# A change to a kernel

A Trainium2 kernel in raw Bass. Each change is traced through the code before it is run; then its result is given, and at the end why.

## The inputs

From the reference program:

~~~python
D_MODEL = 1024
BATCH = 1
SEQ = 1024
DEPTH = 1
GRID_W = 64
CTX_LEN = 256
HEAD_DIM = 64
W_SC = D_MODEL // 4
W_NA = D_MODEL // 2
NA_HEADS = W_NA // HEAD_DIM
W_CF = D_MODEL // 4
D_MIX = W_SC + W_NA + W_CF
SC_K = 3
CF_K = 31
NA_ROWS = 8
NA_COLS = 16
NORM_EPS = 1e-6
LN_EPS = 1e-5
PROJ_SIZES = [W_SC] * 4 + [W_NA] * 4 + [W_CF] * 3
PROJ_SPLITS = [int(s) for s in np.cumsum(PROJ_SIZES)[:-1]]
D_PROJ = int(sum(PROJ_SIZES))
_first_inputs = first_inputs
_narrow_inputs = first_inputs
A_HEADS = 4
A_HEAD_DIM = 64
A_WIDTH = A_HEADS * A_HEAD_DIM
IDX_HEADS = 4
IDX_DIM = 64
TOPK_MAX = 256
B_GROUPS = 4
B_WIDTH = 256
B_GROUP_DIM = B_WIDTH // B_GROUPS
CHUNK = 128
C_HEADS = 4
C_HEAD_DIM = 32
C_V_DIM = 2 * C_HEAD_DIM
C_WIDTH = C_HEADS * C_V_DIM
N_BRANCH = 3
D_FF = 4 * D_MODEL
Q_BLOCK = 128
EPS = 1e-6
NEG = -1e30
N_IN = sum(IN_SIZES)
_first_inputs_2 = second_inputs
_narrow_inputs_2 = second_inputs
BRANCH_WIDTH = 512
ATTN_HEADS = 8
ATTN_KV_HEADS = 2
WINDOW = 128
def setup_inputs(seed=0):
    out = dict(first_inputs(seed))
    for name, value in second_inputs(seed + 1).items():
        if name != "x":
            out[name + "_2"] = value
    for name, value in third_inputs(seed + 2).items():
        if name != "x":
            out[name + "_3"] = value
    return out
def setup_inputs(seed=0):
    import zlib
    import numpy as np
    out = dict(_drawn_inputs(seed))
    spreads = {}
    factors = {'ctx': 8.0, 'c_ctx': 8.0, 'diff_lambda_2': 26.744, 'attn_sinks_3': 6.074, 'ssd_D_3': 7.962}
    for name, (base, spread) in spreads.items():
        noise = np.random.default_rng([zlib.crc32(name.encode()), seed]).standard_normal(out[name].shape)
        drawn = base * np.exp(spread * noise) if base else spread * noise
        out[name] = __import__('jax').numpy.asarray(drawn.astype(out[name].dtype))
    for name, factor in factors.items():
        out[name] = (out[name] * factor).astype(out[name].dtype)
    return out
~~~

## The kernel

This version passes the check below. Parts that the changes do not touch are left out, as marked.

~~~python
from contextlib import ExitStack
from itertools import chain
import numpy as np
import concourse.bass as bass
from concourse import mybir
ALU = mybir.AluOpType
ACT = mybir.ActivationFunctionType
F32 = mybir.dt.float32
BF16 = mybir.dt.bfloat16
I32 = mybir.dt.int32
F32R = mybir.dt.float32r
AX = mybir.AxisListType.X
NEG = -1.0e30
D = 1024
S = 1024
NT = 8
KT = 8
class Lane:
    def __init__(self, e, sem, passed, chunks=None):
        self.e, self.sem, self.passed, self.chunks = e, sem, passed, chunks
        self.n, self.prev = 0, None
    def wait_ge(self, sem, value):
        if self.passed.get(sem.num, 0) < value:
            self.e.wait_ge(sem, value)
            self.passed[sem.num] = value
    def own(self):
        if self.prev is not None:
            self.wait_ge(*self.prev)
# ... lines 29 to 31 left out
    def step(self):
        self.n += 1
        self.prev = (self.sem, self.n)
        return self.sem, 1
    def give(self, sig):
        sig.n += 1
        self.prev = (sig.sem, sig.n)
        return sig.sem, 1
# ... lines 40 to 45 left out
        self.prev = u.free
# ... lines 47 to 53 left out
    def at(self, k):
        return self.sem, self.base + k
# ... lines 56 to 68 left out
        self.before, self.free = (bank.s_free, bank.uses - 1), (bank.s_free, bank.uses)
# ... lines 70 to 74 left out
        self.banks, self.at = list(banks), 0
# ... lines 76 to 78 left out
        self.at = (i + 1) % len(self.banks)
# ... lines 80 to 82 left out
        self.slot, self.buf, self.w, self.src, self.there, self.before = slot, buf, view, src, there, before
# ... lines 84 to 87 left out
        self.before = [b for i in slots for b in p.slast[i]]
        self.there = [p.expect(f"slot_{i}") for i in slots]
        use, free = p.closes + 2 * len(p.announced), max([b.closed for b in self.before])
        self.at = max(p.chunks[-1].at if p.chunks else 0, min(use, max(free + 1, use - 3)))
        p.nsplit += len(slots)
        self.count, self.done, self.closed = p.nsplit, None, None
# ... lines 94 to 104 left out
class Prog:
# ... lines 106 to 110 left out
        engines = {"T": nc.tensor, "V": nc.vector, "A": nc.scalar, "G": nc.gpsimd}
# ... lines 112 to 115 left out
        self.lanes = [{k: Lane(e, None if k == "T" else self.sem(f"{names[k]}_{strand}"), passed[k], chunks[k])
                       for k, e in engines.items()} for strand in ("first", "second", "third")]
# ... lines 118 to 122 left out
    def sig(self, name):
        old = self.signals.get(name)
        self.signals[name] = Signal(self.sem(name), old.n if old else 0)
        return self.signals[name]
# ... lines 127 to 131 left out
    def sb(self, ctx, shape, dt=F32):
        self.n += 1
        place = -(-self.nc.sbuf_base // 32) * 32
        buf = ctx.enter_context(self.nc.sbuf_tensor(f"t{self.n}", shape, dt))
        self.places[buf.name] = place
        return buf
    def rounded(self, buf, shape, skip=0, dt=F32R):
        self.n += 1
        return self.nc.alloc_sbuf_tensor_at(f"t{self.n}", shape, dt, offset=self.places[buf.name] + skip)
# ... lines 141 to 145 left out
    def weight(self, src, kt, cols):
# ... lines 147 to 243 left out
def mm(T, out, pairs, start=True, stop=True):
# ... lines 245 to 277 left out
def rest(n):
    for _ in range(n):
        yield
def pe_section_T(p, s, T, name, src, cols, ready, hT=None, kt=KT, w=None):
# ... lines 282 to 299 left out
def pe_section_N(p, s, T, name, src, cols, ready, kt=KT, w=None):
# ... lines 301 to 315 left out
def pe_split_T(p, s, T, name, src, cols, ready, h=None):
    h = h or p.h
    for c in range((cols + 127) // 128):
        n = min(128, cols - c * 128)
        w = p.chunk(src[:, c * 128:c * 128 + n], KT, n)
        for q in range(2):
            u = s.U[name, c, q] = p.g.next()
            T.wait_ge(*u.before)
            T.wait_ge(*p.s_wlow.at(w.count))
# ... lines 325 to 336 left out
def pe_split_N(p, s, T, name, src, cols, ready, h=None):
    h, w = h or p.h, p.chunk(src, KT, cols)
    for t in range(NT):
        u = s.U[name, t] = p.g.next()
        T.wait_ge(*u.before)
        T.wait_ge(*p.s_wlow.at(w.count))
# ... lines 343 to 367 left out
def pool_splits(p, G):
    for c in due(p, G):
        n = c.size()
        for q, i in enumerate(c.slots):
            G.wait_ge(*p.s_whigh.at(c.count - len(c.slots) + q + 1))
# ... lines 373 to 385 left out
def on_split_N(p, s, name, L, empty, splits=None):
    for t in range(NT):
        yield from rest(KT // 2 - 1)
# ... lines 389 to 392 left out
def on_section_T(s, name, cols, empty):
    for c in range((cols + 127) // 128):
        for h in range(2):
            yield from rest(KT - 1)
            empty(c, h, s.U[name, c, h])
            yield
def on_section_N(s, name, empty):
    for t in range(NT):
        yield from rest(KT // 2 - 1)
# ... lines 402 to 407 left out
class Norm:
    def __init__(self, p, name, n, x, ready, junk, bufs, dest, g=None, last_g=None, loaded=(), wait=(), pair=False,
# ... lines 410 to 412 left out
        self.g, self.last_g, self.loaded, self.wait, self.pair = g, last_g, loaded, wait, pair
        self.after = after
        self.steps = 5 if last_g is not None else 3
        self.U, self.K = {}, {}
        of = "context" if after is not None else "norm"
        self.s_sq2, self.s_root2, self.s_scaled = [p.sig(f"{of}_{x}") for x in ("squares", "root", "scaled")]
        if last_g is not None:
            self.s_sq1, self.s_root1, self.s_x = p.sig("last_squares"), p.sig("last_root"), p.sig("last_scaled")
        if pair:
            self.s_high = p.sig("norm_high")
# ... lines 423 to 439 left out
def dve_norm(N, t, k, p, V):
    v, x = V.e, N.x[:, t, :]
    if N.last_g is not None and k == 1:
# ... lines 443 to 445 left out
    if k == N.steps - 2:
# ... lines 447 to 451 left out
        elif N.after is not None:
            V.wait_ge(*N.after.U[N.after.n - 2 + t, 1].full)
        if N.g is None:
# ... lines 455 to 466 left out
def act_norm(N, t, k, p, A):
    a, x = A.e, N.x[:, t, :]
    if N.last_g is not None and k == 0:
# ... lines 470 to 472 left out
        a.activation(N.junk, x, ACT.Square, accum_out=p.sm[:, t:t + 1]).then_inc(*A.give(N.s_sq1))
    if k == N.steps - 3:
        if N.last_g is not None:
# ... lines 476 to 480 left out
        a.activation(N.junk, x, ACT.Square, accum_out=p.sm[:, 8 + t:9 + t]).then_inc(*A.give(N.s_sq2))
# ... lines 482 to 488 left out
def pool_norm(N, t, k, p, G):
    if N.last_g is not None and k == 0:
# ... lines 491 to 501 left out
class Branches:
    def __init__(self, p, order, kt, cols, gate_src, weight_src, outs):
# ... lines 504 to 506 left out
        self.s_high, self.s_rest, self.s_parts = p.sig("branch_high"), p.sig("first_branch_rest"), p.sig("branch_parts")
# ... lines 508 to 513 left out
    def sum(self, p, m, bufs):
# ... lines 515 to 517 left out
        self.s_gate, self.s_sum = p.sig("gate"), p.sig("branch_added")
# ... lines 519 to 523 left out
    def sum_split(self, p, mlow, mhigh):
        self.mlow, self.mhigh = mlow, mhigh
        self.s_mhigh, self.s_mparts = p.sig("sum_high"), p.sig("sum_parts")
# ... lines 527 to 538 left out
def rest_of_gates(gates):
    yield from rest(len(gates) * 2 * KT)
# ... lines 541 to 555 left out
def pool_gates(p, G, gates):
    for g in gates:
        for h in range(2):
            yield from rest(KT - 1)
# ... lines 560 to 567 left out
def pe_products(p, B, T):
    def rows(i, w, ks):
        ch, br, h, c = B.pieces[i]
        n, hs, u = B.order.index(br), slice(h * 512, h * 512 + 512), B.U[i]
# ... lines 572 to 576 left out
    for i, (ch, br, h, c) in enumerate(B.pieces):
        if (h, c) == (0, 0):
            w = p.chunk(B.weight_src(br, ch), B.kt, B.cols)
        if i == 0:
            T.wait_ge(*p.s_wlow.at(w.count))
# ... lines 582 to 585 left out
        elif i >= 4:
            B.U[i] = p.g.next()
            T.wait_ge(*B.U[i].before)
            T.wait_ge(*p.s_wlow.at(w.count))
# ... lines 590 to 595 left out
def dve_products(p, B, V, split_sum):
# ... lines 597 to 602 left out
    def sum_left(i):
        if split_sum and i in B.whole:
            V.wait_ge(*B.s_mhigh.at(B.whole.index(i) + 1))
# ... lines 606 to 649 left out
def sp_products(p, B, SP, beside):
    n, per = len(B.bufs), 2 * B.cols // 128
    for i, (ch, br, h, c) in enumerate(B.pieces):
        j = (B.order.index(br) * 8 + ch * (B.cols // 128) + c) * 2 + h
# ... lines 654 to 668 left out
    off, at = {}, 0
# ... lines 670 to 675 left out
    at, m = p.off[name]
# ... lines 677 to 679 left out
def block1(p):
    with ExitStack() as c1:
        s = Stage()
        s.qT, s.kT = [p.sb(c1, [128, 4, S]) for _ in range(2)]
        s.vv, s.gg = [p.sb(c1, [128, NT, 512]) for _ in range(2)]
        s.aT, s.cT = [p.sb(c1, [128, 2, S]) for _ in range(2)]
# ... lines 686 to 703 left out
def modulate(p, s, c2):
# ... lines 705 to 710 left out
    s.s_silu, s.s_csb, s.s_ab = p.sig("silu_c"), p.sig("c_over_columns"), p.sig("scale_and_shift")
# ... lines 712 to 720 left out
def pe_modulate(p, s, T):
    T.wait_ge(*p.t_const)
    cs2 = s.cs[:, :].rearrange("p (w k) -> p k w", w=2)
    for i in range(8):
        s.N.round(i, pe_norm, p, T)
        w = p.weight(p.a["w_ada"][0, :, i * 256:i * 256 + 256], KT, 256)
# ... lines 727 to 745 left out
def dve_modulate(p, s, V):
# ... lines 747 to 750 left out
    v.tensor_copy(s.csb[:, :, :], s.cs[:, 0:8].unsqueeze(2).broadcast_to([128, 8, 128])).then_inc(*V.give(s.s_csb))
# ... lines 752 to 762 left out
    bv = vec(p, "b_ada")[:, 0:16].unsqueeze(2).broadcast_to([128, 16, 2])
# ... lines 764 to 777 left out
def act_modulate(p, s, A):
# ... lines 779 to 793 left out
    for w, x in ((0, p.hT), (1, s.hcT)):
        for k in range(1, KT, 2):
            a.activation(x[:, k, :], x[:, k, :], ACT.Identity, scale=s.ab[:, 2 * w, k:k + 1],
                         bias=s.ab[:, 2 * w + 1, k:k + 1]).then_inc(*A.step())
# ... lines 798 to 817 left out
def pe_project1(p, s, T):
# ... lines 819 to 821 left out
    for ch in range(2):
        w = p.weight(win[:, 1536 + ch * 256:1792 + ch * 256], KT, 256)
# ... lines 824 to 830 left out
    for ch in range(2):
        w = p.weight(win[:, 2048 + ch * 256:2304 + ch * 256], KT, 256)
# ... lines 833 to 864 left out
def act_project1(p, s, A):
    a = A.e
    for ch in range(2):
        for c in range(2):
            u = s.U[f"q{ch}", c, 0]
            A.wait_ge(*u.full)
            a.activation(half(s.qT, ch * 2 + c, 0), u.x[:, :], ACT.Copy, scale=0.125).then_inc(*A.free(u))
# ... lines 872 to 900 left out
def mix1(p, s, c2):
# ... lines 902 to 908 left out
    s.s_max, s.s_osb = p.sig("row_max"), p.sig("attention_out")
    s.s_conv, s.s_free = p.sig("short_conv_done"), p.sig("gate_used")
    s.s_taps, s.s_act, s.s_cf = p.sig("taps_done"), p.sig("conformer_squares"), p.sig("conformer_silu")
# ... lines 912 to 934 left out
def pe_attention1(p, s, T):
# ... lines 936 to 939 left out
    for n in range(64):
# ... lines 941 to 943 left out
        P, PT = s.pb[n % 2], s.pt[n % 2]
# ... lines 945 to 947 left out
        turn(p, T, ua, [P[:, b * 128:b * 128 + 128] for b in range(4)]).then_inc(*T.fill(ua))
        ub = s.U["turn_b", n] = p.g.next()
        T.wait_ge(*ub.before)
        ins = turn(p, T, ub, [P[:, nw + b * 128:nw + b * 128 + 128] for b in range(2)])
        if nw > 512:
            ins = T.e.transpose(ub.x[0:64, 256:384], P[:, 512:576], p.ident[:, :])
# ... lines 954 to 959 left out
        cols = slice(h * 64, h * 64 + 64)
# ... lines 961 to 978 left out
def dve_scores1(p, s, V, n):
# ... lines 980 to 987 left out
    bias = s.tb[:, h, slot:slot + nw // 64, :].rearrange("p s c -> p (s c)")
    v.tensor_tensor(x[:, 0:nw], x[:, 0:nw], bias, ALU.add).then_inc(*V.step())
# ... lines 990 to 1032 left out
def act_scores1(p, s, A, n):
# ... lines 1034 to 1040 left out
    A.e.activation(s.pb[n % 2][:, 0:nw + 256], u.x[:, 0:nw + 256], ACT.Exp, bias=s.mx[:, n % 16:n % 16 + 1],
                   accum_out=s.sums[:, n % 16:n % 16 + 1]).then_inc(*A.free(u))
# ... lines 1043 to 1071 left out
def pe_gates1(p, s, T):
    for ch in range(4):
        w = p.weight(p.a["w_ada"][0, :, 2 * D + ch * 256:2 * D + ch * 256 + 256], KT, 256)
# ... lines 1075 to 1084 left out
def pe_branches1(p, s, T):
# ... lines 1086 to 1095 left out
    yield from both(rest(60), gates(), 1.0)
# ... lines 1097 to 1107 left out
def dve_branches1(p, s, V):
# ... lines 1109 to 1111 left out
    for ch in range(4):
        yield from rest(KT // 2 - 1)
# ... lines 1114 to 1125 left out
    for c in range(2):
        v.tensor_scalar(aT[:, c, :], u_[:, c, :], w[:, 1, c:c + 1], None, ALU.mult).then_inc(*V.step())
        V.own()
        v.scalar_tensor_tensor(aT[:, c, 1:S], u_[:, c, 0:S - 1], w[:, 0, c:c + 1], aT[:, c, 1:S],
                               ALU.mult, ALU.add).then_inc(*V.step())
        V.own()
        v.scalar_tensor_tensor(aT[:, c, 0:S - 1], u_[:, c, 1:S], w[:, 2, c:c + 1], aT[:, c, 0:S - 1],
# ... lines 1133 to 1144 left out
    def taps():
        V.own()
        for c in range(2):
# ... lines 1148 to 1150 left out
            for k in range(31):
# ... lines 1152 to 1154 left out
                lo, hi = max(0, -sh), min(S, S - sh)
# ... lines 1156 to 1187 left out
def act_branches1(p, s, A):
    a, u_ = A.e, s.t1024
    yield from rest(4 * (KT // 2))
# ... lines 1191 to 1210 left out
    yield from both(rest(60), gates(), 1.0)
    for h in range(2):
# ... lines 1213 to 1219 left out
        for c in range(2):
            x = half(s.cT, c, h)
            a.activation(x, x, ACT.Silu, scale=vec(p, "ln_cf_g")[:, c:c + 1],
                         bias=vec(p, "ln_cf_b")[:, c:c + 1]).then_inc(*(A.give(s.s_cf) if c else A.step()))
        yield
    yield from on_section_T(s, "cg", 256, gate(ACT.Silu, lambda c, h: [s.K["cg", 0, h]] if c else []))
class AddOut:
    def __init__(self, p, operands, wh, src, begin, t_x, gate=None):
        self.src, self.begin, self.t_x, self.gate = src, begin, t_x, gate
        self.operands = [(m, p.rounded(m, m.shape), hi) for m, hi in operands]
        self.pairs = [(hi[:, k, :], lo[:, k, :]) for m, lo, hi in self.operands for k in range(m.shape[1])]
        self.ahead = [p.weight(src[:, ch * 256:ch * 256 + 256], KT, 256) for ch in range(4)]
        self.lows = [p.rounded(w.buf, [128, KT, 256]) for w in self.ahead]
        self.highs = [*wh, wh[0], p.rounded(self.ahead[0].buf, [128, KT, 256])]
        self.U, self.K = {}, {}
        self.s_whigh, self.s_w = p.sig("out_weight_high"), p.sig("out_weight_parts")
        self.s_thigh, self.s_tile = p.sig("out_tile_high"), p.sig("out_tile_parts")
PASSES = ((0,), (1,), (2, 3))
def pe_add_out(p, o, T, after):
    T.all_of(o.begin)
    for chs in PASSES:
        for t in range(NT):
            ts = slice(t * 128, t * 128 + 128)
# ... lines 1243 to 1256 left out
def dve_add_out(p, o, V, after):
    v = V.e
    def weight(ch):
# ... lines 1260 to 1262 left out
    def tile(t):
        ts = slice(t * 128, t * 128 + 128)
# ... lines 1265 to 1269 left out
    weight(0)
# ... lines 1271 to 1273 left out
    for chs in PASSES:
        for t in range(NT):
            for ch in chs:
                if ch == 0:
                    if t + 2 < NT:
                        tile(t + 2)
                    if t == 3:
                        weight(1)
                elif ch == 1 and t < 2:
                    weight(2 + t)
# ... lines 1284 to 1286 left out
                if o.gate is None:
# ... lines 1288 to 1300 left out
def act_add_out(p, o, A, after):
    a = A.e
    def weight(ch):
# ... lines 1304 to 1307 left out
    def tile(t):
        ts = slice(t * 128, t * 128 + 128)
# ... lines 1310 to 1313 left out
    weight(0)
    tile(0)
    tile(1)
    for t in range(2, NT):
        tile(t)
        if t == 5:
            weight(1)
    weight(2)
    weight(3)
    for t in range(NT):
        after(t)
def out1(p, s, c2):
# ... lines 1326 to 1331 left out
    high = [p.rounded(s.gg, [128, 2, S]), p.rounded(s.vv, [128, 4, S]), p.rounded(s.gg, [128, 2, S], 8 * S)]
    o = AddOut(p, list(zip((s.aT, s.qT, s.cT), high)), (w0, p.rounded(p.hT, [128, KT, 256])), p.a["w_out"][0],
               s.begin, t_x, (s.gate, s.tmp))
    t_spill = [p.expect(f"x{t}") for t in range(NT)]
    p.h = (tiled(p.rounded(p.hT, [128, KT, S])), p.rounded(p.xt, [128, NT, KT, 128]).rearrange("p t k c -> p k t c"))
# ... lines 1337 to 1369 left out
BATCHES = ((2, 3, 4), (5, 6, 7))
# ... lines 1371 to 1386 left out
def block2(p, th):
# ... lines 1388 to 1391 left out
    with ExitStack() as c1:
        s.aqT, s.iqT, s.cqT, s.ckT, s.ybT = [p.sb(c1, [128, 2, S]) for _ in range(5)]
# ... lines 1394 to 1400 left out
    p.hh, p.hl = p.rounded(p.hT, [128, KT, S]), p.sb(p.ctx, [128, KT, S], F32R)
    return mlp(p, mT, s.begin)
def mix2(p, s, c2):
# ... lines 1404 to 1406 left out
    s.kiT = p.sb(c2, [128, S])
    s.rb = [p.sb(c2, [128, 512]) for _ in range(2)]
    select_buffers(p, s, c2)
    s.P1 = [p.sb(c2, [128, S]) for _ in range(2)]
    P2 = p.sb(c2, [128, 2, S])
# ... lines 1412 to 1430 left out
    B.parts(*([[y[:, k, :] for k in range(2)] for y in ys] for ys in (
        (s.aqT, s.ybT, s.cqT), [p.rounded(y, [128, 2, S]) for y in (s.aqT, s.ybT, s.cqT)],
        [p.rounded(y, [128, 2, S]) for y in (s.iqT, P2, s.ckT)])))
    s.s_ws, s.s_lam = p.sig("sgu_weights_masked"), p.sig("lambda_exp")
    s.s_kroot, s.s_knormed = p.sig("key_roots"), p.sig("keys_normed")
    s.s_p, s.s_sq, s.s_out = p.sig("difference"), p.sig("root_of_squares"), p.sig("attention_out")
    s.s_vroot, s.s_vnormed, s.s_sgu = p.sig("gate_roots"), p.sig("gate_normed"), p.sig("gated_units")
    one, two, three_ = p.lanes
    pe_mix2(p, s, one["T"], two["T"], three_["T"])
    for br in (1, 2):
        p.announce(B.weight_src(br, 0), 2, 512)
    dve_mix2(p, s, one["V"], two["V"], three_["V"])
    act_mix2(p, s, one["A"], two["A"], three_["A"])
    pool_mix2(p, s, one["G"], two["G"], three_["G"])
    sp_mix2(p, s, p.sp)
def finish_branches2(p, s):
    B, one = s.B, p.lanes[0]
    p.g = Ring([*p.pg, p.po])
    B.sum(p, p.xt, [b[:, :] for b in s.gs + s.rb])
# ... lines 1450 to 1454 left out
def pe_turn_weights(p, s, T, key, P, nblk):
    s.parts[key] = []
    for g in range(0, nblk, 4):
# ... lines 1458 to 1460 left out
        turn(p, T, u, [P[:, (g + b) * 128:(g + b) * 128 + 128] for b in range(m)]).then_inc(*T.fill(u))
# ... lines 1462 to 1470 left out
def pe_times_values(p, s, T, key, po, out, values, last):
    g, n = 0, len(s.parts[key])
    for j, (i, m, u) in enumerate(s.parts[key]):
        T.wait_ge(*u.free)
        PT = s.pt[i % len(s.pt)]
# ... lines 1476 to 1486 left out
    th, win, flags = s.th, s.win, set()
# ... lines 1488 to 1504 left out
def selected(flags, n):
    if n % 4 == 0 and n >= 8:
        yield from until(flags, ("index", n // 4))
def picking(batch, flags):
    yield from rest(2 + 31 * len(batch))
    for i in batch:
        yield from rest(2)
        flags.add(("index", i))
        yield
def index_units(batch):
    return [(i, k0, min(512, (i + 1) * 128 - k0), h) for i in batch for k0 in range(0, (i + 1) * 128, 512)
            for h in range(4)]
def pe_index2(p, s, T, flags):
    T.wait_ge(*s.U["iq", 1, 1].free)
    T.wait_ge(*s.U["kt", 1].free)
    for batch in BATCHES:
        for i, k0, m, h in index_units(batch):
            hp = 64 * (h % 2)
            u = s.U["index", i, k0, h] = p.g.next()
            T.wait_ge(*u.before)
            mm(T, u.x[:, 0:m], [(s.iqT[hp:hp + 64, h // 2, i * 128:i * 128 + 128], s.kiT[hp:hp + 64, k0:k0 + m])]
               ).then_inc(*T.fill(u))
            yield
        yield from picking(batch, flags)
# ... lines 1529 to 1569 left out
def pe_filler2(p, s, T, flags):
    th, win = s.th, s.win
    yield from pe_split_N(p, s, T, "sv", win[:, 1348:1604], 256, th)
    yield from both(rest(NT), pe_split_N(p, s, T, "su", win[:, 1092:1348], 256, th), 4.0)
# ... lines 1574 to 1656 left out
        v.tensor_copy(s.kn[:, t, 64:128], s.kn[:, t, 0:64]).then_inc(*V.give(s.s_knormed))
    for name, dst in (("cq", s.cqT), ("ck", s.ckT)):
        for c in range(2):
            u = s.U[name, c, 0]
            V.wait_ge(*u.full)
            if name == "cq":
                v.tensor_scalar(half(dst, c, 0), u.x[:, :], 32.0 ** -0.5, None, ALU.mult).then_inc(*V.free(u))
            else:
                v.tensor_copy(half(dst, c, 0), u.x[:, :]).then_inc(*V.free(u))
    for t in range(0, NT, 2):
        u = s.U["cv", t]
        V.wait_ge(*u.full)
        v.tensor_copy(s.cv[:, t, :], u.x[:, 0:256]).then_inc(*V.free(u))
    flags = set()
    attention = chain(dve_diff2(p, s, Vd), until(flags, "av"), dve_attend2(p, s, Vd, flags))
    beside = chain(dve_filler2(p, s, Vf, flags), rest_of_gates(range(24)))
    run(both(dve_index2(p, s, V, flags), both(attention, beside, R2), R1))
def select_buffers(p, s, c2):
    q = s.q = Stage()
    s.sc = {i: p.sb(c2, [128, (i + 1) * 128]) for i in range(2, NT)}
# ... lines 1677 to 1688 stand in the diff
def pool_select_consts(s, G):
    q = s.q
    for b in range(31):
        G.e.memset(q.bits[:, b:b + 1], 1 << b).then_inc(*G.step())
    for i in range(2, NT):
        G.e.memset(q.least[:, i - 2:i - 1], float((i + 1) * 128 - TOP + 1)).then_inc(*G.step())
        G.e.memset(q.span[:, i - 2:i - 1], float(2 * TOP - 1 - (i + 1) * 128)).then_inc(
            *(G.step() if i < NT - 1 else G.give(q.s_consts)))
def dve_index2(p, s, V, flags):
    v = V.e
    V.wait_ge(*s.U["kt", 1].full)
    n = 0
    for x, batch in enumerate(BATCHES):
        for i, k0, m, h in index_units(batch):
            sc, r, wt = s.sc[i][:, k0:k0 + m], s.rb[n % 2][:, 0:m], s.iw[:, i, h:h + 1]
            V.wait_ge(*s.U["index", i, k0, h].free)
            V.own()
            if h == 0:
                v.tensor_scalar(sc, r, wt, None, ALU.mult).then_inc(*V.step())
            else:
                v.scalar_tensor_tensor(sc, r, wt, sc, ALU.mult, ALU.add).then_inc(*V.step())
            s.K["score", n] = V.prev
            n += 1
            if h == 3 and k0 + m == (i + 1) * 128:
                dg = s.sc[i][:, k0 + m - 128:k0 + m]
                V.own()
                v.tensor_tensor(dg, dg, p.tri[:, :], ALU.add).then_inc(*V.step())
            yield
        yield from dve_threshold(s, V, x)
        yield from dve_picked(s, V, x, flags)
def dve_count(s, V, x, i, than, op):
    q = s.q
    k = len(q.written)
    if k >= 2:
        V.wait_ge(*q.written[k - 2])
    V.e.tensor_scalar(q.unread[x][k % 2][:, 0:(i + 1) * 128], s.sc[i][:, :], than, 0.0, op, ALU.add,
                      accum_out=q.count[:, i - 2:i - 1]).then_inc(*V.step())
    q.written.append(V.prev)
def dve_threshold(s, V, x):
    v, q, batch, g = V.e, s.q, BATCHES[x], slice(3 * x, 3 * x + 3)
    V.wait_ge(*q.s_consts.at(1))
    V.own()
    for i in batch:
        dve_count(s, V, x, i, 0.0, ALU.is_ge)
    v.memset(q.P[:, g], 0.0).then_inc(*V.step())
    V.own()
# ... lines 1735 to 1769 stand in the diff
        c, nk, sc = i - 2, (i + 1) * 128, s.sc[i][:, :]
        T, need, (tie, rank) = q.T[:, c:c + 1], q.need[:, c:c + 1], [b[:, 0:nk] for b in q.ties[x]]
        V.own()
        v.tensor_scalar(sc, sc, q.sign[:, c:c + 1], None, ALU.mult).then_inc(*V.step())
        V.own()
        dve_count(s, V, x, i, T, ALU.is_gt)
        counted = V.prev
        v.tensor_scalar(tie, sc, T, None, ALU.is_equal).then_inc(*V.step())
        tied = V.prev
        yield
        V.wait_ge(*counted)
        v.tensor_scalar(need, q.count[:, c:c + 1], -1.0, float(TOP), ALU.mult, ALU.add).then_inc(*V.step())
        V.wait_ge(*tied)
        v.tensor_tensor_scan(rank, tie, tie, 0.0, ALU.add, ALU.max).then_inc(*V.step())
        yield
        V.own()
        v.scalar_tensor_tensor(tie, rank, need, tie, ALU.is_gt, ALU.mult).then_inc(*V.step())
        V.own()
        v.scalar_tensor_tensor(s.notsel[i][:, :], sc, T, tie, ALU.is_lt, ALU.add).then_inc(*V.step())
        flags.add(("index", i))
# ... lines 1790 to 1914 left out
def act_mix2(p, s, A, Ad, Af):
# ... lines 1916 to 1921 left out
    for c in range(2):
        for h in range(2):
            u = s.U["iq", c, h]
            A.wait_ge(*u.full)
            a.activation(half(s.iqT, c, h), u.x[:, :], ACT.Copy, scale=0.125).then_inc(*A.free(u))
            closed(p, A, act_splits)
    for g in range(2):
        u = s.U["kt", g]
        A.wait_ge(*u.full)
        a.activation(s.kiT[:, g * 512:g * 512 + 512], u.x[:, :], ACT.Identity, scale=vec(p, "idx_g")[:, 0:1],
                     bias=vec(p, "idx_b")[:, 0:1]).then_inc(*A.free(u))
    for name, dst in (("cq", s.cqT), ("ck", s.ckT)):
        for c in range(2):
# ... lines 1935 to 1937 left out
            a.activation(half(dst, c, 1), u.x[:, :], ACT.Copy, scale=32.0 ** -0.5 if name == "cq" else 1.0
# ... lines 1939 to 1941 left out
        u = s.U["cv", t]
        A.wait_ge(*u.full)
        a.activation(s.cv[:, t, :], u.x[:, 0:256], ACT.Copy).then_inc(*A.free(u))
        if t % 4 == 3:
            closed(p, A, act_splits)
    flags = set()
    attention = chain(act_diff2(p, s, Ad), until(flags, "av"), act_attend2(p, s, Ad, flags))
    beside = chain(act_filler2(p, s, Af, flags), act_gates(p, s.B, Af, range(24)))
    run(both(act_index2(p, s, A, flags), both(attention, beside, R2), R1))
    for br in (1, 2):
        run(act_high_parts(s.B, A, br, range(2)))
def act_index2(p, s, A, flags):
    n = 0
    for batch in BATCHES:
        for i, k0, m, h in index_units(batch):
            u = s.U["index", i, k0, h]
            A.wait_ge(*u.full)
            if n >= 2:
                A.wait_ge(*s.K["score", n - 2])
# ... lines 1961 to 1967 stand in the diff
        u = s.U["diff", n, c]
        m = s.mx[:, (n % 2) * 4 + c:(n % 2) * 4 + c + 1]
        A.wait_ge(*s.K["diff_max", n, c])
        if n >= 2:
            A.wait_ge(*(s.K["diff_p", n - 2] if c else s.p1_done[n - 2]))
        A.e.activation((s.P2 if c else s.P1)[n % 2][:, 0:nk], u.x[:, 0:nk], ACT.Exp, bias=m,
                       accum_out=(s.s2 if c else s.s1)[:, n % 8:n % 8 + 1]).then_inc(*A.free(u))
def act_diff2(p, s, A):
    act_diff_scores(p, s, A, 0)
    yield
    for n in range(4 * NT):
        i, h = n // 4, n % 4
        yield
        act_turned(s, A, ("diff", n))
        yield
        if n + 1 < 4 * NT:
            act_diff_scores(p, s, A, n + 1)
            yield
        yield
# ... lines 1987 to 1996 left out
def act_filler2(p, s, A, flags):
# ... lines 1998 to 2004 left out
    yield from both(rest(NT), on_split_N(p, s, "su", A, gelu(s.u), act_splits), 4.0)
# ... lines 2006 to 2010 left out
    def copy(dst, scale):
        def empty(c, h, u):
            A.wait_ge(*u.full)
            a.activation(half(dst, c, h), u.x[:, :], ACT.Copy, scale=scale).then_inc(*A.free(u))
# ... lines 2015 to 2022 left out
def act_attend_scores(p, s, A, n):
# ... lines 2024 to 2026 left out
    A.e.activation(s.P1[n % 2][:, 0:nk], u.x[:, 0:nk], ACT.Exp, bias=s.amx[:, n % 8:n % 8 + 1],
                   accum_out=s.asum[:, n % 8:n % 8 + 1]).then_inc(*A.free(u))
# ... lines 2029 to 2048 left out
def pool_mix2(p, s, G, Gd, Gf):
    G.all_of(s.begin)
    G.all_of(s.t_c)
    G.e.affine_select(out=s.wsT[:, :, :], in_=s.wsT[:, :, :], compare_op=ALU.is_ge, fill=0.0, base=0,
# ... lines 2053 to 2060 left out
    flags = set()
    def index():
        for batch in BATCHES:
            yield from rest(len(index_units(batch)))
            yield from picking(batch, flags)
# ... lines 2066 to 2078 left out
    run(both(index(), both(attention, beside, R2), R1))
# ... lines 2080 to 2098 left out
def pool_filler2(p, s, G, flags):
# ... lines 2100 to 2110 left out
    yield from rest(NT)
# ... lines 2112 to 2126 left out
def mlp(p, mT, begin):
    with ExitStack() as c1:
        s = Stage()
        s.begin, s.mT = begin, mT
        s.hh, s.hl = p.sb(c1, [128, 8, S], F32R), p.hl
        one = p.lanes[0]
        with ExitStack() as c2:
            g, junk, b0, b1 = [p.sb(c2, [128, D]) for _ in range(4)]
            hi, w0 = [p.sb(c2, [128, KT, n], F32R) for n in (S, 256)]
            t_g, t_x = p.expect("z0"), [p.expect(f"x{t}") for t in range(NT)]
            o = AddOut(p, [(mT, hi)], (w0, p.rounded(s.hh, [128, KT, 256])), p.a["w_out_2"][0], begin, t_x)
# ... lines 2138 to 2156 left out
        s.ah, s.al = [p.sb(c1, [128, 4, S], F32R) for _ in range(2)]
# ... lines 2158 to 2161 left out
        for f in range(8):
            s.chunks += [(p.weight(p.a["w_ff1_2"][0, :, f * 512 + c * 256:f * 512 + c * 256 + 256], 8, 256), 8)
                         for c in range(2)]
            s.chunks += [(p.weight(p.a["w_ff2_2"][0, f * 512:f * 512 + 512, c * 512:c * 512 + 512], 4, 512), 4)
                         for c in range(2)]
        s.t_g = [p.expect("z0"), p.expect("z1")]
        s.rows = [p.rounded(s.hh, [128, 8, S], 0, F32)[:, q, :] for q in range(5)]
        s.t_spill = [p.expect("z2") for _ in range(NT)]
        s.used = {}
        s.s_high, s.s_split, s.s_act = p.sig("mlp_weight_high"), p.sig("mlp_weight_parts"), p.sig("mlp_act_parts")
# ... lines 2172 to 2187 left out
def pe_mlp(p, s, T):
    T.all_of(s.begin)
    for f in range(8):
        for c in range(4):
# ... lines 2192 to 2194 left out
            for h in range(2):
                hs = slice(h * 512, h * 512 + 512)
# ... lines 2197 to 2203 left out
        for cs in ((0, 1, 2, 3),) if f == 7 else ((0,), (1,), (2,), (3,)):
            for t in range(NT):
                ts = slice(t * 128, t * 128 + 128)
# ... lines 2207 to 2221 left out
    s.N.finish(pe_norm, p, T, beside=lambda t: pe_early(p, s.N, t, T))
# ... lines 2223 to 2226 left out
def pe_early(p, N, t, T):
    e = p.early
    T.wait_ge(*e.u.before)
    T.wait_ge(*p.s_wlow.at(e.w.count))
# ... lines 2231 to 2342 left out
        self.place, self.at = place, 0
# ... lines 2344 to 2352 left out
def block3(p, out, th):
    with ExitStack() as c1:
# ... lines 2355 to 2359 left out
        s.yA, s.yC, s.gs = take(4, S), take(4, S), [take(512) for _ in range(4)]
        s.room, s.rest = room, room[:, take.at:22784]
# ... lines 2362 to 2367 left out
        one, two = p.lanes[0], p.lanes[1]
# ... lines 2369 to 2375 left out
        run(both(pe_window(p, s.w, s, one["T"]), pe_gates(p, B, two["T"], GATES[0], th), Q1))
# ... lines 2377 to 2379 left out
        run(both(act_window(p, s.w, s, one["A"]), act_gates(p, B, two["A"], GATES[0]), Q1))
        run(both(pool_window(p, s.w, s, one["G"]), pool_gates(p, two["G"], GATES[0]), Q1))
# ... lines 2382 to 2390 left out
        run(both(pe_ssd(p, s.d, s, one["T"]), pe_gates(p, B, two["T"], GATES[1], th), Q2))
# ... lines 2392 to 2394 left out
        run(both(act_ssd(p, s.d, s, one["A"]), act_gates(p, B, two["A"], GATES[1]), Q2))
        run(both(pool_ssd(p, s.d, s, one["G"]), pool_gates(p, two["G"], GATES[1]), Q2))
# ... lines 2397 to 2399 left out
        ke = p.rounded(p.xt, [128, 2, S], 6144 * 4)
        B.parts([[y[:, k, :] for k in range(4)] for y in (s.yA, s.g.yT, s.yC)],
                [[p.rounded(s.room, [128, 4, S], q * 4)[:, k, :] for k in range(4)] for q in (0, 10240, 4096)],
# ... lines 2403 to 2411 left out
        run(both(pe_gla(p, s.g, s, one["T"]), pe_gates(p, B, two["T"], GATES[2], th), Q3))
# ... lines 2413 to 2415 left out
        run(both(act_gla(p, s.g, s, one["A"]), gates_and_parts(p, B, two["A"]), Q3))
        run(both(pool_gla(p, s.g, s, one["G"]), chain(pool_gates(p, two["G"], GATES[2][:4]),
                                                          pool_first_rest(B, two["G"], range(2)),
                                                          pool_gates(p, two["G"], GATES[2][4:]),
                                                          pool_first_rest(B, two["G"], range(2, 4))), Q3))
# ... lines 2421 to 2426 left out
def finish_branches(p, s):
    B, one = s.B, p.lanes[0]
    s.mT = s.rest[:, 4096:12288].rearrange("p (k s) -> p k s", s=S)
    B.sum(p, s.mT, s.gs)
    B.sum_split(p, p.rounded(s.room, [128, KT, S], (10240 + 4096) * 4), p.rounded(p.xt, [128, KT, S]))
    s.x = [p.rounded(p.hl, [128, KT, S], 0, F32)[:, 4 + t, :] for t in range(4)] + [p.hT[:, t, :] for t in range(4)]
# ... lines 2433 to 2460 left out
def pe_out3(p, B, o, T, ch):
    w = p.chunk(p.a["w_out_3"][0][:, ch * 256:ch * 256 + 256], KT, 256)
    def rows(t, ks):
        ts = slice(t * 128, t * 128 + 128)
# ... lines 2465 to 2468 left out
    T.wait_ge(*p.s_wlow.at(w.count))
# ... lines 2470 to 2535 left out
def pe_window(p, w, s, T):
# ... lines 2537 to 2541 left out
    for n in range(2 * NT):
# ... lines 2543 to 2549 left out
        P = w.pb[n % 2]
        T.wait_ge(*w.U["band", n].free)
        for b0 in range(0, 4 * nb, 4):
            u = p.g.next()
            T.wait_ge(*u.before)
            turn(p, T, u, [P[:, (b0 + b) * 128:(b0 + b) * 128 + 128] for b in range(4)]).then_inc(*T.fill(u))
# ... lines 2556 to 2633 left out
def dve_window_prepare(p, w, s, V):
# ... lines 2635 to 2666 left out
    for g in range(3 * NT):
        yield from rest(KT // 2 - 1)
# ... lines 2669 to 2673 left out
def dve_window(p, w, s, V):
# ... lines 2675 to 2678 left out
    for n in range(2 * NT):
# ... lines 2680 to 2690 left out
        yield from rest(len(w.parts[n]))
# ... lines 2692 to 2730 left out
def act_window_prepare(p, w, s, A):
# ... lines 2732 to 2763 left out
    for g in range(3 * NT):
        yield from rest(KT // 2 - 1)
# ... lines 2766 to 2774 left out
def act_window(p, w, s, A):
# ... lines 2776 to 2781 left out
    for n in range(2 * NT):
# ... lines 2783 to 2790 left out
        yield from rest(len(w.parts[n]))
# ... lines 2792 to 2802 left out
def act_band(w, A, n):
    a, t = A.e, n // 2
    nk, u, P = (256 if t else 128), w.U["band", n], w.pb[n % 2]
# ... lines 2806 to 2810 left out
    for e4 in range(4):
        a.activation(P[:, e4 * nk:e4 * nk + nk], s3[:, SLOT[e4], :], ACT.Exp, bias=m[:, e4:e4 + 1],
                     accum_out=sums[:, e4:e4 + 1]).then_inc(*(A.free(u) if e4 == 3 else A.step()))
    a.activation(e, e, ACT.Exp).then_inc(*A.give(w.s_sink))
def pool_window_prepare(p, w, s, G):
# ... lines 2816 to 2820 left out
    for g in range(3 * NT):
        yield from rest(KT // 2 - 1)
# ... lines 2823 to 2830 left out
def pool_masks(w, G):
# ... lines 2832 to 2834 left out
    g.affine_select(out=w.msk[:, :], in_=w.msk[:, :], compare_op=ALU.is_ge, fill=NEG, base=-1,
                    pattern=[[1, 256]], channel_multiplier=-1).then_inc(*G.step())
    G.own()
    g.affine_select(out=w.msk[:, :], in_=w.msk[:, :], compare_op=ALU.is_ge, fill=NEG, base=128,
                    pattern=[[-1, 256]], channel_multiplier=1).then_inc(*G.give(w.s_msk))
def pool_window(p, w, s, G):
    pool_splits(p, G)
    yield
    for n in range(2 * NT):
        yield from rest(2 * len(w.parts[n]) + (n + 2 < 2 * NT))
# ... lines 2845 to 2857 left out
def window_setup(p, s):
    take = Places(s.rest)
    w = s.w = Stage()
    w.kT, w.av = take(2, S), take(NT, 128)
    w.cc, w.sn, w.cck, w.snk3 = [take(NT, 64) for _ in range(4)]
    w.pb = [take(S) for _ in range(2)]
# ... lines 2864 to 2870 left out
    w.s_msk, w.s_abs, w.s_sin, w.s_root = p.sig("band_mask"), p.sig("angle_abs"), p.sig("angle_sin"), p.sig("rope_root")
    w.s_rot, w.s_sink, w.s_osb = p.sig("rotated"), p.sig("sink_exp"), p.sig("attention_out")
    w.parts, w.pt_done, w.pb_done = {}, [], []
def ssd_setup(p, s):
    take = Places(s.rest)
# ... lines 2876 to 2879 left out
    d.raw = [take(S) for _ in range(2)]
# ... lines 2881 to 2885 left out
    d.acs = take(S)[0:8, :]
# ... lines 2887 to 2897 left out
    d.s_msk, d.s_zero, d.s_conv, d.s_exp, d.s_ln, d.s_col = (p.sig("chunk_mask"), p.sig("state_zero"), p.sig("conv_silu"),
                                                           p.sig("dt_exp"), p.sig("dt_ln"), p.sig("a_exp"))
    d.s_ea, d.s_acs, d.s_dec, d.s_een, d.s_decay, d.s_xd, d.s_cb = (
        p.sig("decay_exp"), p.sig("dt_scan"), p.sig("chunk_decay"), p.sig("end_decay"), p.sig("decays"),
        p.sig("x_decayed"), p.sig("scores_decayed"))
    d.s_state, d.s_skip, d.s_gated, d.s_root, d.s_y = (p.sig("state"), p.sig("skip"), p.sig("gated"), p.sig("ssd_root"),
                                                      p.sig("ssd_out"))
# ... lines 2905 to 2931 left out
def pe_ssd(p, d, s, T):
# ... lines 2933 to 2936 left out
    def front(t):
        tl = slice(t * 128, t * 128 + 128)
        u = d.U["decay", t] = p.s.next()
        T.wait_ge(*u.before)
        for h in range(8):
            ins = mm(T, u.x[:, h * 128:h * 128 + 128],
                     [(p.ident[0:8, h:h + 1].broadcast_to([8, 128]), d.acs[:, tl])])
# ... lines 2944 to 3006 left out
def dve_ssd_prepare(p, d, s, V):
# ... lines 3008 to 3016 left out
    def conv(tile):
# ... lines 3018 to 3023 left out
        for k in range(3):
            sh = 3 - k
            V.own()
            v.scalar_tensor_tensor(y[:, sh:S], r[:, 0:S - sh], w[:, k, tile:tile + 1], y[:, sh:S],
                                   ALU.mult, ALU.add).then_inc(*V.step())
        d.K["conv", tile] = V.prev
    for tile in range(8):
        for h in range(2):
            yield from rest(KT - 1)
# ... lines 3033 to 3046 left out
    v.memset(d.seg[:, 0:S:64], 0.0).then_inc(*V.step())
# ... lines 3048 to 3146 left out
def act_ssd_prepare(p, d, s, A):
# ... lines 3148 to 3155 left out
    for tile in range(8):
        yield from rest(KT - 1)
        closed(p, A, act_splits)
        yield
        yield from rest(KT - 1)
# ... lines 3161 to 3171 left out
    def dt(c, h, u):
        hs = slice(h * 512, h * 512 + 512)
        A.wait_ge(*u.full)
        a.activation(d.x[:, hs], u.x[0:8, :], ACT.Identity, bias=d.col[:, 0:1]).then_inc(*A.free(u))
# ... lines 3176 to 3181 left out
    a.activation(d.l, d.l, ACT.Exp, scale=-1.0).then_inc(*A.give(d.s_exp))
# ... lines 3183 to 3195 left out
def act_ssd(p, d, s, A):
# ... lines 3197 to 3199 left out
    def front(t):
# ... lines 3201 to 3211 left out
        for h in range(8):
            a.activation(dcy[:, h, :], s3[:, h, :], ACT.Exp, bias=nak[:, h:h + 1]
# ... lines 3214 to 3221 left out
    for t in range(NT):
# ... lines 3223 to 3233 left out
        for g in range(2):
            x = slice(g * 256, g * 256 + 256)
            a.activation(d.tm[:, x], d.ys[t % 2][:, x], ACT.Square, accum_out=d.rms[:, g:g + 1]).then_inc(*A.step())
# ... lines 3237 to 3241 left out
def pool_ssd_prepare(p, d, s, G):
# ... lines 3243 to 3248 left out
    g.affine_select(out=d.msk[:, :], in_=d.msk[:, :], compare_op=ALU.is_ge, fill=NEG, base=0,
# ... lines 3250 to 3300 left out
    g.at = [take(4, 128) for _ in range(2)]
# ... lines 3302 to 3388 left out
def act_gla_prepare(p, g, s, A):
# ... lines 3390 to 3413 left out
    for cc in range(2):
        for h in range(2):
            u = g.U["up", cc, h]
            A.wait_ge(*u.full)
            a.activation(half(g.bcm, cc, h), u.x[:, :], ACT.Identity, bias=bg[:, cc:cc + 1]).then_inc(*A.free(u))
# ... lines 3419 to 3425 left out
    a.activation(g.ki, g.ki, ACT.Exp, scale=-1.0).then_inc(*A.give(g.s_exp))
# ... lines 3427 to 3432 left out
    a.activation(g.ke, g.ke, ACT.Exp, scale=1.0 / 16).then_inc(*A.step())
    a.activation(g.ki, g.bcm, ACT.Exp, scale=-1.0 / 16).then_inc(*A.step())
    gates(1, range(4, NT))
    a.activation(g.qd, g.bcm, ACT.Exp, scale=1.0 / 16).then_inc(*A.step())
    a.activation(g.dec, g.b4[:, :, :, 63], ACT.Exp, scale=1.0 / 16).then_inc(*A.give(g.s_decay))
# ... lines 3438 to 3446 left out
def pool_gla_prepare(p, q, s, G):
# ... lines 3448 to 3452 left out
    g.memset(q.seg[:, 0:S:64], 0.0).then_inc(*G.give(q.s_seg))
# ... lines 3454 to 3624 left out
~~~

## The check

Each version is built for the chip and then run in the instruction-level simulator with its race detector on. The run must end, and the outputs must be finite and agree with the reference within bounds. A version can fail by a data race, a semaphore race, a deadlock, NaN or inf, wrong values, a read of memory that it has not written, or a refusal by the build. The simulator fills memory that was never written with NaN and refuses most reads of bytes that still belong to an earlier tile.

## Change 1, to the kernel above

~~~diff
--- before.py
+++ after.py
@@ -1677,12 +1677,14 @@
     s.notsel = {i: p.rounded(s.sc[i - 1], [128, (i + 1) * 128], 0, BF16) for i in range(3, NT)}
     s.notsel[2] = p.sb(c2, [128, 3 * 128], BF16)
     q.unread = [[p.rounded(s.sc[7], [128, S], skip, BF16) for skip in (0, 2048)],
-                [p.rounded(b, [128, S], 0, BF16) for b in s.rb]]
+                [p.rounded(s.kiT, [128, S], 0, BF16), p.rounded(s.iqT, [128, S], 0, BF16)]]
+    q.unread_signs = [p.rounded(b, [128, S], 0, BF16) for b in s.rb]
+    q.s_trial, q.s_signs = p.sig("threshold_bit_set"), p.sig("signs_summed")
     q.ties = [(s.sc[6][:, :], s.sc[5][:, :]), (s.kiT[:, :], s.iqT[:, 0, :])]
     q.written = []
     small = p.sb(c2, [128, 60])
     q.least, q.span, q.count, q.sign, q.T, q.need = [small[:, a:a + 6] for a in range(0, 36, 6)]
-    q.P, q.trial = small[:, 36:42], small[:, 42:48]
+    q.P, q.trial, q.most = small[:, 36:42], small[:, 42:48], small[:, 48:51]
     ints = p.sb(c2, [128, 48], I32)
     q.taken, q.bits = ints[:, 0:6], ints[:, 16:48]
     q.s_consts = p.sig("selection_bits")
@@ -1735,35 +1737,80 @@
     v.tensor_scalar(q.T[:, g], q.count[:, g], float(TOP), None, ALU.is_ge).then_inc(*V.step())
     V.own()
     v.tensor_scalar(q.sign[:, g], q.T[:, g], 2.0, -1.0, ALU.mult, ALU.add).then_inc(*V.step())
-    signed = V.prev
     v.tensor_tensor(q.span[:, g], q.span[:, g], q.T[:, g], ALU.mult).then_inc(*V.step())
     V.own()
     v.tensor_tensor(q.least[:, g], q.least[:, g], q.span[:, g], ALU.add).then_inc(*V.step())
     yield
-    V.wait_ge(*signed)
+    V.own()
     for i in batch:
         v.tensor_scalar(s.sc[i][:, :], s.sc[i][:, :], q.sign[:, i - 2:i - 1], None, ALU.mult).then_inc(*V.step())
+    if x:
+        for i, weight in ((5, 1.0), (6, 2.0), (7, 2.0)):
+            v.tensor_scalar(q.most[:, i - 5:i - 4], q.least[:, i - 2:i - 1], -weight, (i + 1) * 128 + weight - 1.0,
+                            ALU.mult, ALU.add).then_inc(*V.step())
     dve_trial(q, V, g, 30)
     yield
-    for b in range(30, -1, -1):
-        V.own()
-        for i in batch:
+    if x == 0:
+        for b in range(30, -1, -1):
+            V.own()
+            for i in batch:
+                dve_count(s, V, x, i, q.trial[:, i - 2:i - 1], ALU.is_ge)
+                if i < batch[-1]:
+                    yield
+            V.own()
+            v.tensor_tensor(q.taken[:, g], q.count[:, g], q.least[:, g], ALU.is_ge).then_inc(*V.step())
+            dve_taken(q, V, g, b)
+            yield
+    else:
+        for b in range(30, -1, -1):
+            V.own()
+            dve_count(s, V, x, 5, q.trial[:, 3:4], ALU.is_lt)
+            yield
+            yield
+            V.own()
+            V.wait_ge(*q.s_signs.at(2 * (31 - b)))
+            v.tensor_tensor(q.taken[:, g], q.count[:, g], q.most, ALU.is_le).then_inc(*V.step())
+            dve_taken(q, V, g, b)
+            yield
+        two = slice(4, 6)
+        v.scalar_tensor_tensor(q.trial[:, two], q.P[:, two], 0.75 * 2.0 ** -23, q.P[:, two], ALU.mult, ALU.add
+                               ).then_inc(*V.step())
+        V.own()
+        for i in (6, 7):
             dve_count(s, V, x, i, q.trial[:, i - 2:i - 1], ALU.is_ge)
-            if i < batch[-1]:
-                yield
-        V.own()
-        v.tensor_tensor(q.taken[:, g], q.count[:, g], q.least[:, g], ALU.is_ge).then_inc(*V.step())
-        V.own()
-        v.copy_predicated(q.P[:, g], q.taken[:, g], q.trial[:, g]).then_inc(*V.step())
-        V.own()
-        if b:
-            dve_trial(q, V, g, b - 1)
-        else:
-            v.tensor_tensor(q.T[:, g], q.P[:, g], q.sign[:, g], ALU.mult).then_inc(*V.step())
+        V.own()
+        v.tensor_tensor(q.taken[:, two], q.count[:, two], q.least[:, two], ALU.is_ge).then_inc(*V.step())
+        V.own()
+        v.copy_predicated(q.P[:, two], q.taken[:, two], q.trial[:, two]).then_inc(*V.step())
+    V.own()
+    v.tensor_tensor(q.T[:, g], q.P[:, g], q.sign[:, g], ALU.mult).then_inc(*V.step())
+def dve_taken(q, V, g, b):
+    V.own()
+    V.e.copy_predicated(q.P[:, g], q.taken[:, g], q.trial[:, g]).then_inc(*V.step())
+    V.own()
+    if b:
+        dve_trial(q, V, g, b - 1)
+def act_signs(s, A, flags):
+    q, n = s.q, 0
+    yield from rest(2)
+    for b in range(31):
+        A.wait_ge(*q.s_trial.at(31 + b + 1))
+        for i in (7, 6):
+            if n >= 2:
+                A.wait_ge(*q.s_signs.at(n - 1))
+            A.e.activation(q.unread_signs[n % 2][:, 0:(i + 1) * 128], s.sc[i][:, :], ACT.Sign,
+                           bias=q.trial[:, i - 2:i - 1], scale=-1.0, accum_out=q.count[:, i - 2:i - 1]
+                           ).then_inc(*A.give(q.s_signs))
+            n += 1
+            yield
+        yield
+    for i in BATCHES[1]:
+        yield from rest(2)
+        flags.add(("index", i))
         yield
 def dve_trial(q, V, g, b):
     V.e.tensor_tensor(q.trial[:, g].bitcast(I32), q.P[:, g].bitcast(I32),
-                      q.bits[:, b:b + 1].broadcast_to([128, 3]), ALU.bitwise_or).then_inc(*V.step())
+                      q.bits[:, b:b + 1].broadcast_to([128, 3]), ALU.bitwise_or).then_inc(*V.give(q.s_trial))
 def dve_picked(s, V, x, flags):
     v, q = V.e, s.q
     for i in BATCHES[x]:
@@ -1961,7 +2008,7 @@
             A.e.activation(s.rb[n % 2][:, 0:m], u.x[:, 0:m], ACT.Relu).then_inc(*A.free(u))
             n += 1
             yield
-        yield from picking(batch, flags)
+        yield from (act_signs(s, A, flags) if batch is BATCHES[1] else picking(batch, flags))
 def act_diff_scores(p, s, A, n):
     nk = (n // 4 + 1) * 128
     for c in range(2):
~~~

### Trace

1. The diff, in order.
- `select_buffers`: `q.unread[1]` moves from the two `s.rb` buffers to BF16 views of `s.kiT` and `s.iqT` at offset 0. The `s.rb` views become `q.unread_signs`. Signals `s_trial` and `s_signs` are new, and `q.most` is `small[:, 48:51]`.
- `dve_threshold`: the wait on `signed` becomes `V.own()`, and `q.most` is computed for x = 1. For x = 0 the loop keeps its form, with its tail in `dve_taken`. For x = 1 only tile 5 is counted on DVE, tiles 6 and 7 come from ACT, and one more try follows for 6 and 7.
- `act_signs` is new. It writes `q.unread_signs` and `q.count`, waits on `s_trial` and increments `s_signs`.
- `dve_trial` increments `s_trial` in place of the lane's semaphore.
- `act_index2` runs `act_signs` in place of `picking` for the second batch.

2. Bounds and operands. `small` is 60 wide, and 48:51 lies past `trial` (42:48) and inside it. Each view in `unread[1]` needs 1024 × 2 = 2048 bytes, while `kiT` has 4096 per partition and `iqT` has 8192. ACT reads and writes SBUF with a [128,1] bias and an accumulator output, which the Trainium skill's page on ScalarE gives for ACTIVATE. `q.most` is written at 0, 1 and 2 for tiles 5, 6 and 7 before its first read, with `V.own()` between. These are in order.

3. Does ACT wait for the right trial? `dve_trial` runs 31 times for x = 0 (bit 30, then 29 to 0), so `s_trial` stands at 31. For x = 1 the trials raise it to 32, 33, ..., 62. `act_signs` waits `q.s_trial.at(31 + b + 1)`: 32 at trip 0, 47 at trip 15, 62 at trip 30. Each trial is preceded by `V.own()` after the `copy_predicated` that sets P. The counts match.

4. Does DVE wait for both sums? ACT gives two per trip, tile 7 and then 6. DVE waits `at(2 * (31 - b))`: 2 at b = 30, 32 at b = 15, 62 at b = 0. That wait stands before the read of `q.count`. ACT overwrites `count[4:6]` only after the next trial, which follows that read. The last DVE counts of 6 and 7 come after 62. This place is closed.

5. The sign buffers. Signs n = 0 and 1 write `rb[0]` and `rb[1]`, which DVE read as index scores. Trial 32 comes after all scores and a `V.own()`, so those reads are done. From n = 2, `s_signs.at(n - 1)` means sign n−2 has finished, so each buffer is free before reuse. ACT's reads of `sc[7]` and `sc[6]` end by 62, before `dve_picked` rescales them.

6. Could the waits form a cycle? On DVE, x = 1 has 3 yields per bit. On ACT each trip has 3: tile 7, tile 6 and the bare one, after `rest(2)`. DVE's wait for a pair stands in the third step, and ACT issues the pair in the first two. ACT's wait for the next trial stands in the step after DVE issues it. The tail has 3 yields per tile, as `picking` has. The interleaving helper `both` is left out, but the step counts agree with the old 2 + 93, so no cycle is seen.

7. Are the sums used rightly? The sign sum is lt − gt = 2·lt + eq − nk. The bound is −2L + nk + 1, so the test is 2·lt + eq ≤ 2nk + 1 − 2L. With eq of 0 or 1 this is lt ≤ nk − L, the same as ge ≥ L. With more ties a valid trial can be refused, and the extra try just above P is then there to mend it. For tile 5, weight 1 gives lt ≤ nk − L. The arithmetic is plausible.

8. The new home of the junk writes: are PE's reads of `kiT` and `iqT` over at the first x = 1 count? DVE waited on `s.U["index", i, k0, h].free` for every unit. ACT releases that after `u.full`, which PE's matmul fills. The reads are done.

9. The same two buffers are also `q.ties[1] = (s.kiT, s.iqT[:, 0, :])`. Which one does each count in `dve_picked` write? `dve_count` takes `q.unread[x][k % 2]` with k = `len(q.written)`. For x = 0: first counts k = 0 to 2, 93 in the bit loop k = 3 to 95, picks k = 96 to 98. For x = 1: first counts k = 99 to 101, 31 for tile 5 k = 102 to 132, two extra k = 133 and 134, picks k = 135, 136 and 137 for tiles 5, 6 and 7.

10. Tile 5, k = 135, odd: the count writes `iqT`. `tie` then writes `kiT`, which is disjoint. `rank` writes `iqT` after `V.wait_ge(*counted)` and `V.wait_ge(*tied)`. Ordered.

11. Tile 6, k = 136, even: the count writes bytes 0 to 1791 of `kiT` (896 BF16). The next lines are `counted = V.prev` and `v.tensor_scalar(tie, sc, T, None, ALU.is_equal)`, where `tie` is `s.kiT[:, 0:896]` in F32, bytes 0 to 3583. Does any wait or yield stand between? `V.own()` precedes the count. Inside it, `V.wait_ge(*q.written[k - 2])` concerns k = 134. `V.wait_ge(*counted)` comes only after `tie` has been issued and a yield. So two DVE instructions write the same bytes with nothing that waits for the first.

12. Does issue order on DVE close this? The Trainium skill's page on VectorE says the pipeline drain between ops is not a data-visibility fence, and it measured stale same-engine reads without a semaphore. It does not describe write after write. `dve_count` itself waits for count k−2 before reusing a junk buffer that nothing reads, which is a guard for exactly this kind of pair. The old code had junk in `rb` and ties in `kiT`, and x = 0 keeps them apart too (`sc[7]` against `sc[6]`, `sc[5]`). The separation is lost here.

13. Tile 7, k = 137, odd: junk goes to `iqT` and `tie` to `kiT`, so it is ordered as tile 5 was. The parity makes tile 6 the only overlap.

14. Weighing. Handshake, step counts and arithmetic hold. The overlap in step 11 is fixed by the program on every schedule, since k is a build-time number. Values would probably still come out right with in-order writes, so the race detector is expected to be the first to object, at the tie write for tile 6. The remaining doubt is whether it counts same-engine writes.

Verdict before the run: it fails with a data race (chance of passing: 10 in 100).

### Result

The version failed with a data race.

~~~text
RaceCondition: Single-core race (core 0)
WRITE(t63) without proper synchronization with prior op WRITE(t80_5360) which is DVE instruction #1405, but this WRITE is only synchronized with DVE instructions through #1404.
Prior Instruction I-11014 : DVE TensorScalarPtr wait:S[dve_first]>=589 out=[dt.bfloat16@t80_5360_set:[[1024, 128], [1, 896]], dt.float32@t84_set+16:[[60, 128], [1, 1]]] in=[dt.float32@t70_set:[[896, 128], [1, 896]], dt.float32@t84_set+28:[[60, 128], [1, 1]], 0] op0=AluOpType.is_gt reverse0=False op1=AluOpType.add reverse1=False apply_transpose=False is_tensor_scalar_addr=False is_scalar_tensor_tensor=False is_tensor_tensor_scan=False negate_second_output=False  update:S[dve_first]++1
Current Instruction I-11015 : DVE TensorScalarPtr out=[dt.float32@t63_set:[[1024, 128], [1, 896]]] in=[dt.float32@t70_set:[[896, 128], [1, 896]], dt.float32@t84_set+28:[[60, 128], [1, 1]]] op0=AluOpType.is_equal reverse0=False op1=AluOpType.bypass reverse1=False apply_transpose=False is_tensor_scalar_addr=False is_scalar_tensor_tensor=False is_tensor_tensor_scan=False negate_second_output=False  update:S[dve_first]++1
~~~

## Trying a fix

Step 11 found it: t80_5360 is the BF16 view of `kiT` that count 136 fills, t63 is `kiT` as `tie`, and 896 columns of t70 mark tile 6. DVE #1405 is that count; the `tie` write is covered only through #1404.

~~~diff
--- before.py
+++ after.py
@@ -1774,4 +1774,5 @@
             yield
         two = slice(4, 6)
+        q.unread[1] = q.unread_signs
         v.scalar_tensor_tensor(q.trial[:, two], q.P[:, two], 0.75 * 2.0 ** -23, q.P[:, two], ALU.mult, ALU.add
                                ).then_inc(*V.step())
~~~

Counts 133 to 137 now write the `rb` views, apart from both tie buffers. DVE has already waited for `s_signs` at 62, so ACT's sign writes there are finished, and `written[k - 2]` still orders reuse. No space is added. Later users of `rb` follow DVE picks as in the passing kernel. The remaining risk is a hidden fault after tile 6, or in the sign sums' values. Chance of passing: 85 in 100.

The patched version passed the check.

The run confirms that with the junk of counts 133 to 137 in the `rb` views, the check finds no race; the patched version was not run on a chip. This cures the fault: count and `tie` no longer share bytes, and no wait is added. For these five counts it gives up the move away from `s.rb`. That later users of `rb` follow the picks "as in the passing kernel" rests partly on left-out lines.

## Why change 1 failed

The deciding rule comes from the message: a second DVE write to the same bytes needs a wait or an explicit drain that covers the first, even when nothing reads what the first wrote. For the second batch the same lines in the original kernel were protected because junk lay in `s.rb` and the ties in `s.kiT` and `s.iqT`.

Harm on a chip is unclear and not run: the VectorE page measures stale same-engine reads.

The trace in hindsight. Steps 9 and 11 decided it, and their count recounts correctly.

Step 3 is false in "Each trial is preceded by `V.own()` after the `copy_predicated` that sets P": the bit-30 trial of each batch has no `copy_predicated` of that batch before it, and P comes from `v.memset(q.P[:, g], 0.0)`. Its counts 31, 32, 47 and 62 are right.

Step 6 rested on the left-out helper `both`. Step 14's in-order values were a guess. The result settles that the checker counts same-engine write pairs on DVE. The patched version keeps the ACT handshake and passed, so the check found no fault in it and no second fault showed.

To carry over. To keep a discarded output safe when it is moved onto a buffer that also serves as scratch, count the alternating index through to each later use and check that a wait or an explicit drain that covers the discarded write stands before the next read or write of those bytes, even when both are on DVE.
